# A change to a kernel

A Trainium2 kernel in Tile. Each change is traced through the code before it is run; then its result is given, and at the end why.

## The inputs

From the reference program:

~~~python
D_MODEL = 1024
BATCH = 1
SEQ = 512
DEPTH = 1
N_MEM = 256
EPS = 1e-6
D_FF = 2816
HG_HEADS = 4
HG_DK = 128
HG_DV = 128
HG_CHUNK = 64
HG_K = HG_HEADS * HG_DK
HG_V = HG_HEADS * HG_DV
HG_COLS = 2 * HG_K + 2 * HG_V
DIL_GROUPS = ((128, 1), (512, 4), (2048, 16))
DIL_HEADS = 4
DIL_DH = 128
DIL_W = DIL_HEADS * DIL_DH
DIL_COLS = len(DIL_GROUPS) * 3 * DIL_W
ALIBI_HEADS = len(DIL_GROUPS) * DIL_HEADS
MEM_HEADS = 4
MEM_DH = 128
MEM_W = MEM_HEADS * MEM_DH
N_BRANCH = 3
GATE_COLS = N_BRANCH * D_MODEL
SPLITS = (HG_K, 2 * HG_K, 2 * HG_K + HG_V, HG_COLS, HG_COLS + DIL_COLS, HG_COLS + DIL_COLS + MEM_W)
D_IN = HG_COLS + DIL_COLS + MEM_W + GATE_COLS
kernel_name = 'hybrid_hgrn2_dilated_alibi_macaron'
_drawn_inputs = setup_inputs
def setup_inputs(seed: int = 0) -> dict:
    key = jax.random.key(seed)
    ks = jax.random.split(key, 22)
    f32 = jnp.float32
    def w(k, shape, fan_in):
        return jax.random.normal(k, shape, f32) * (fan_in ** -0.5)
    def gain(k, n):
        return 1.0 + 0.05 * jax.random.normal(k, (DEPTH, n), f32)
    return {
        'x': jax.random.normal(ks[0], (BATCH, SEQ, D_MODEL), f32),
        'mem': jax.random.normal(ks[1], (BATCH, N_MEM, D_MODEL), f32),
        'ffn1_pre_w': gain(ks[2], D_MODEL),
        'ffn1_w_gu': w(ks[3], (DEPTH, D_MODEL, 2 * D_FF), D_MODEL),
        'ffn1_w_down': w(ks[4], (DEPTH, D_FF, D_MODEL), D_FF),
        'ffn1_post_w': gain(ks[5], D_MODEL),
        'mix_pre_w': gain(ks[6], D_MODEL),
        'w_in': w(ks[7], (DEPTH, D_MODEL, D_IN), D_MODEL),
        'b_gate': 0.01 * jax.random.normal(ks[8], (DEPTH, GATE_COLS), f32),
        'hg_lb_logits': 0.1 * jax.random.normal(ks[9], (DEPTH + 1, HG_K), f32),
        'hg_norm_w': gain(ks[10], HG_DV),
        'mem_norm_w': gain(ks[11], D_MODEL),
        'w_mem_kv': w(ks[12], (DEPTH, D_MODEL, 2 * MEM_W), D_MODEL),
        'w_br_hg': w(ks[13], (DEPTH, HG_V, D_MODEL), HG_V),
        'w_br_dil': w(ks[14], (DEPTH, DIL_W, D_MODEL), DIL_W),
        'w_br_mem': w(ks[15], (DEPTH, MEM_W, D_MODEL), MEM_W),
        'w_out': w(ks[16], (DEPTH, D_MODEL, D_MODEL), D_MODEL),
        'mix_post_w': gain(ks[17], D_MODEL),
        'ffn2_pre_w': gain(ks[18], D_MODEL),
        'ffn2_w_gu': w(ks[19], (DEPTH, D_MODEL, 2 * D_FF), D_MODEL),
        'ffn2_w_down': w(ks[20], (DEPTH, D_FF, D_MODEL), D_FF),
        'ffn2_post_w': gain(ks[21], D_MODEL),
    }
def setup_inputs(seed=0):
    import zlib
    import numpy as np
    out = dict(_drawn_inputs(seed))
    spreads = {}
    factors = {'b_gate': 8.0,
     'hg_lb_logits': 58.933,
     'mem_norm_w': 6.583,
     'ffn2_post_w': 3.481,
     'hg_norm_w': 8.0}
    for name, (base, spread) in spreads.items():
        noise = np.random.default_rng([zlib.crc32(name.encode()), seed]).standard_normal(out[name].shape)
        drawn = base * np.exp(spread * noise) if base else spread * noise
        out[name] = jnp.asarray(drawn.astype(out[name].dtype))
    for name, factor in factors.items():
        out[name] = (out[name] * factor).astype(out[name].dtype)
    return out
~~~

## The kernel

This version passes the check below.

~~~python
from contextlib import ExitStack
import concourse.bass as bass
import concourse.tile as tile
from concourse import mybir
from concourse.masks import make_identity
from concourse._compat import with_exitstack
F32 = mybir.dt.float32
F32R = mybir.dt.float32r
U32 = mybir.dt.uint32
AF = mybir.ActivationFunctionType
ALU = mybir.AluOpType
AX = mybir.AxisListType
PSUM = bass.MemoryType.PSUM
DRAM = bass.MemoryType.DRAM
P = 128
T = 512
NT = T // P
D = 1024
KD = D // P
DFF = 2816
NF = DFF // P
NMEM = 256
EPS = 1e-6
H = 4
SCALE = P ** -0.5
MASKED = 1.0e30
CHUNK = 64
NCH = T // CHUNK
C_HQ, C_HF, C_HI, C_HOG, C_DIL, C_MQ, C_GATE = 0, 512, 1024, 1536, 2048, 6656, 7168
NSLOT = 37
NW = 18
NSUM = 5
NST = 4
HT = T // 2
ORDER = ("hg0", "dv0", "prep", "hg1", "kv", "dil0", "mq0", "mq1", "dv1", "dil1", "b_hg", "b_mem", "b_dil")
CHUNKS1 = (2, 4, 4, 4, 4, 4)
CHUNKS2 = (2, 4, 4, 4, 4, 4)
LAT = dict(comb=2.0, mem0=1.0, mem1=8.0, mem2=1.5, hg=1.5, hgx=6.0, hg1=6.0, hg2=9.0, hg3=3.0, hg4=3.0, dil0=2.0, dil1=14.0, dil2=3.0,
           dil3=1.5, norm=8.0, mnorm=5.0, start=0.1, step=2.0, keep=2.0)
PLAN = dict(early1=2, plain1=3, early2=2, plain2=3)
HALVES = (slice(0, 512), slice(512, 1024))
class Layer:
    def __init__(self, ctx, tc):
        self.tc, self.nc = tc, tc.nc
        nc = self.nc
        pool = lambda n, b, **k: ctx.enter_context(tc.tile_pool(name=n, bufs=b, **k))
        self.const = pool("const", 1)
        self.wpool = pool("wpool", NW)
        self.stage = pool("stage", NST)
        self.res = pool("res", 1)
        self.slots = pool("slots", NSLOT)
        self.small = pool("small", 4)
        self.ps = pool("ps", 5, space=PSUM)
        self.px = pool("px", 3, space=PSUM)
        self.dram = pool("dram", 1, space=DRAM)
        self.ident = self.const.tile([P, P], F32, name="ident")
        make_identity(nc, self.ident)
        self.mhalf = self.const.tile([P, 4], F32, name="mhalf")
        nc.gpsimd.memset(self.mhalf, -0.5)
        self.xhi = [self.res.tile([P, 4, T], F32R, name=f"xhi{i}") for i in range(2)]
        self.xlo = [self.res.tile([P, 4, T], F32R, name=f"xlo{i}") for i in range(2)]
        self.uT = [(self.xhi[k // 4][:, k % 4, :], self.xlo[k // 4][:, k % 4, :]) for k in range(KD)]
        self.xc = {n: (self.res.tile([P, 4, HT], F32R, name=f"{n}hi"), self.res.tile([P, 4, HT], F32R, name=f"{n}lo"))
                   for n in ("t1", "t2", "t3", "t4")}
        q = lambda i, h: (self.xhi[i][:, :, h * HT:(h + 1) * HT], self.xlo[i][:, :, h * HT:(h + 1) * HT])
        self.xop = {1: q(0, 0), 2: q(1, 0), 3: q(1, 1), 4: self.xc["t4"], 5: self.xc["t1"], 6: self.xc["t2"], 7: self.xc["t3"]}
        self.n = 0
        self.t = 0.0
        self.tasks = []
        self.polling = False
        self.strict = False
    def spawn(self, gen):
        task = [0.0, gen, False]
        self.tasks.append(task)
        self.advance(task)
        return task
    def advance(self, task):
        outer, self.polling = self.polling, True
        try:
            task[0] = self.t + next(task[1])
        except StopIteration:
            task[2] = True
            self.tasks.remove(task)
        self.polling = outer
    def tick(self, us):
        self.t += us
        while not self.polling:
            due = [x for x in self.tasks if x[0] <= self.t]
            if not due:
                break
            self.advance(min(due, key=lambda x: x[0]))
    def need(self, *tasks):
        for task in tasks:
            while not task[2]:
                self.advance(task)
    def uid(self):
        self.n += 1
        return self.n
    def slot(self, shape=(P, T), dt=F32):
        return self.slots.tile(list(shape), dt, tag="slot", name=f"s{self.uid()}")
    def sm(self, n, tag):
        return self.small.tile([P, n], F32, tag=tag, name=f"{tag}_{self.uid()}")
    def psum(self, shape=(P, T)):
        return self.ps.tile(list(shape), F32, tag="ps", name=f"ps{self.uid()}")
    def paux(self, shape=(P, T)):
        return self.px.tile(list(shape), F32, tag="px", name=f"px{self.uid()}")
    def fetch(self, out, in_):
        ins = self.tc.keep_in_program_order(self.nc.sync.dma_start(out=out, in_=in_))
        if self.strict:
            self.anchor = ins.ins
    def bring(self, out, in_):
        if self.strict:
            self.fetch(out, in_)
            return
        with self.tc.issue_after(self.anchor):
            self.nc.sync.dma_start(out=out, in_=in_)
    def pin(self, ins):
        if self.strict:
            self.tc.keep_in_program_order(ins)
    def tt(self, out, a, b, op):
        self.pin(self.nc.vector.tensor_tensor(out=out, in0=a, in1=b, op=op))
    def split(self, hi, lo, src):
        self.pin(self.nc.scalar.activation(hi, src, AF.Copy))
        self.tt(lo, src, hi.bitcast(F32), ALU.subtract)
    def bcast_gain(self, w):
        g = [self.slot() for _ in range(2)]
        for hf in range(2):
            self.fetch(g[hf], w[HALVES[hf]].partition_broadcast(P))
        return g
    def square(self, src, hf, step):
        s = self.small.tile([P, 1], F32, tag=f"ss{hf}", bufs=8, name=f"ss{hf}_{self.uid()}")
        self.pin(self.nc.scalar.activation(self.slot(), src, AF.Square, scale=1.0 / (32.0 * step), accum_out=s))
        return s
    def rstd(self, ss, step):
        v, r = self.sm(1, "v"), self.sm(1, "r")
        self.pin(self.nc.vector.tensor_scalar(out=v, in0=ss[0], scalar1=ss[1], scalar2=EPS / (step * step), op0=ALU.add, op1=ALU.add))
        self.nc.gpsimd.tensor_tensor(out=r, in0=v, in1=self.mhalf[:, :1], op=ALU.pow)
        return r
    def normed(self, src, gain, lat, bank):
        r = self.rstd([self.square(src[hf], hf, 1.0) for hf in range(2)], 1.0)
        us = []
        for hf in range(2):
            u = self.slot()
            self.pin(self.nc.vector.scalar_tensor_tensor(out=u, in0=src[hf], scalar=r, in1=gain[hf], op0=ALU.mult, op1=ALU.mult))
            us.append(u)
        yield lat
        for hf, u in enumerate(us):
            pt = bank((P, 4, P))
            for k in range(4):
                self.transpose(pt[:, k, :], u[:, k * P:(k + 1) * P])
            yield pt
    def prenorm(self, src, gain, t, lat, raw):
        nc = self.nc
        ts = slice(t * P, (t + 1) * P)
        pts = []
        def keep(hf):
            raw[t, hf] = self.slot((P, 4, P))
            nc.scalar.copy(raw[t, hf], pts[hf])
        wait = self.strict and t < 2
        for x in self.normed(src, gain, lat, self.psum if self.strict and t == 1 else self.paux):
            if isinstance(x, float):
                yield x
                continue
            hf = len(pts)
            pts.append(x)
            self.split(self.xhi[hf][:, :, ts], self.xlo[hf][:, :, ts], x)
            if not wait and (t < 2 or hf == 0):
                keep(hf)
        if wait:
            def later():
                yield LAT['keep']
                keep(0)
                keep(1)
            self.spawn(later())
        if t < 2:
            return
        ts = slice((t - 2) * P, (t - 1) * P)
        x11, x21, x12 = raw[t - 2, 0], raw[t - 2, 1], raw[t, 0]
        t1, t2, t3 = self.slot((P, 4, P)), self.slot((P, 4, P)), self.slot((P, 4, P))
        self.tt(t1, x11, x12, ALU.subtract)
        nc.vector.scalar_tensor_tensor(out=t2, in0=t1, scalar=-1.0, in1=pts[1], op0=ALU.mult, op1=ALU.subtract)
        self.tt(t3, x12, pts[1], ALU.subtract)
        for n, x in (("t1", t1), ("t2", t2), ("t3", t3)):
            self.split(self.xc[n][0][:, :, ts], self.xc[n][1][:, :, ts], x)
            yield LAT['comb']
        self.tt(t3, x21, t2, ALU.add)
        self.split(self.xc["t4"][0][:, :, ts], self.xc["t4"][1][:, :, ts], t3)
    def postnorm(self, ss, y, h, step):
        r = self.rstd(ss, step)
        for hf in range(2):
            self.nc.vector.scalar_tensor_tensor(out=h[hf], in0=y[hf], scalar=r, in1=h[hf], op0=ALU.mult, op1=ALU.add)
    def load(self, w, r0, nr, c0, ncol):
        st = self.stage.tile([P, nr, ncol], F32, tag="st", name=f"st{self.uid()}")
        self.bring(st, w.rearrange("(k p) c -> p k c", p=P)[:, r0:r0 + nr, c0:c0 + ncol])
        return st
    def unit(self, shape, slot=False):
        if slot:
            return self.slot(shape, F32R)
        return self.wpool.tile(list(shape), F32R, tag="w", name=f"w{self.uid()}")
    def wsplit(self, src, slot=False):
        hi, lo = self.unit(src.shape, slot), self.unit(src.shape, slot)
        self.split(hi, lo, src)
        return hi, lo
    def wcol(self, st, slot=False):
        ws = [self.wsplit(st[:, 4 * i:4 * i + 4, :], slot) for i in range(2)]
        return [(ws[k // 4][0][:, k % 4, :], ws[k // 4][1][:, k % 4, :]) for k in range(KD)]
    def col_tiles(self, w, c0, n):
        for i in range(n):
            yield self.load(w, 0, KD, c0 + i * P, P)
    def rows(self, w, c0, ncol):
        out = []
        per = 512 // ncol
        for k in range(0, KD, 2 * per):
            st = self.load(w, k, 2 * per, c0, ncol)
            for j in range(0, 2 * per, per):
                hi, lo = self.wsplit(st[:, j:j + per, :])
                out += [(hi[:, i, :], lo[:, i, :]) for i in range(per)]
        return out
    def wops(self, w, c1, c2):
        st = self.load(w, 0, KD, c1, P)
        a11, a12 = st[:, 0:4, :], st[:, 4:8, :]
        a22 = self.stage.tile([P, 4, P], F32, tag="st2", bufs=2, name=f"sh{self.uid()}")
        quarter = lambda h: w.rearrange("(k p) c -> p k c", p=P)[:, 4 * h:4 * h + 4, c2:c2 + P]
        self.bring(a22, quarter(1))
        sums, ops = {}, {}
        def new_sum():
            return self.wpool.tile([P, 4, P], F32, tag="sum", bufs=NSUM, name=f"sum{self.uid()}")
        for n, x in (("s1", a22), ("s3", a11)):
            u = new_sum()
            self.bring(u, quarter(0))
            self.nc.gpsimd.dma_start(out=u, in_=x, accum_op=ALU.add)
            sums[n] = u
        def total(n):
            if n not in sums:
                a, b = {"s2": ("s1", a11), "s4": ("s2", a12)}[n]
                u = new_sum()
                self.tt(u, total(a), b, ALU.add)
                sums[n] = u
            return sums[n]
        def get(j):
            if j not in ops:
                if j == 6:
                    total("s4")
                ops[j] = self.wsplit({1: a11, 2: a12, 4: a22}.get(j) if j in (1, 2, 4) else total({3: "s4", 5: "s1", 6: "s2", 7: "s3"}[j]))
            return ops[j]
        return get
    def pairs(self, specs):
        ahead = None
        for x in specs:
            now, ahead = ahead, self.wops(*x)
            if now:
                yield now
        yield ahead
    def mm3(self, out, lhs, rhs, first, last):
        mm = self.nc.tensor.matmul
        mm(out, lhsT=lhs[0], rhs=rhs[0], start=first, stop=False)
        mm(out, lhsT=lhs[0], rhs=rhs[1], start=False, stop=False)
        mm(out, lhsT=lhs[1], rhs=rhs[0], start=False, stop=last)
        self.tick(3 * 0.2158 * out.shape[-1] / T)
    def mm(self, out, lhsT, rhs, start=True, stop=True, **k):
        self.nc.tensor.matmul(out, lhsT=lhsT, rhs=rhs, start=start, stop=stop, **k)
        self.tick(4 * 0.2158 * out.shape[-1] / T)
    def transpose(self, out, in_):
        self.nc.tensor.transpose(out, in_, self.ident)
        self.tick(0.1095)
    def product(self, out, ops, j, first=True):
        w, x = ops(j), self.xop[j]
        mm = self.nc.tensor.matmul
        for k in range(4):
            lh, ll, rh, rl = w[0][:, k, :], w[1][:, k, :], x[0][:, k, :], x[1][:, k, :]
            mm(out, lhsT=lh, rhs=rh, start=first and k == 0, stop=False, skip_group_check=True)
            mm(out, lhsT=lh, rhs=rl, start=False, stop=False, skip_group_check=True)
            mm(out, lhsT=ll, rhs=rh, start=False, stop=k == 3, skip_group_check=True)
            self.tick(3 * 0.1095)
    def pair(self, ops):
        nc = self.nc
        a, cp, cq = self.psum((P, HT)), self.slot(), self.slot()
        self.product(a, ops, 1)
        nc.scalar.copy(cp[:, :HT], a)
        u, v, p7 = cq[:, :HT], cp[:, HT:], cq[:, HT:]
        b = self.psum((P, HT))
        self.product(b, ops, 6)
        self.tt(u, cp[:, :HT], b, ALU.add)
        c = self.psum((P, HT))
        self.product(c, ops, 5)
        nc.scalar.copy(v, c)
        d = self.psum((P, HT))
        self.product(d, ops, 7)
        nc.scalar.copy(p7, d)
        self.tt(v, p7, v, ALU.subtract)
        self.product(a, ops, 2, False)
        self.product(c, ops, 3, False)
        self.product(d, ops, 4, False)
        return a, u, c, d, v
    def pair_out(self, r, o1, o2):
        a, u, c, d, v = r
        nc = self.nc
        for o, f in ((o1[0], lambda o, g: nc.scalar.copy(o, g(a))), (o1[1], lambda o, g: self.tt(o, g(u), g(c), ALU.add)),
                     (o2[0], lambda o, g: self.tt(o, g(d), g(u), ALU.subtract)), (o2[1], lambda o, g: self.tt(o, g(v), g(u), ALU.subtract))):
            if isinstance(o, tuple):
                f(*o)
            else:
                f(o, lambda x: x)
    def project2(self, ops):
        r = self.pair(ops)
        y1, y2 = self.slot(), self.slot()
        self.pair_out(r, (y1[:, :HT], y1[:, HT:]), (y2[:, :HT], y2[:, HT:]))
        return y1, y2
    def proj_T(self, out, w, x, cs):
        n = len(x)
        for k in range(n):
            self.mm3(out, w[k], (x[k][0][:, cs], x[k][1][:, cs]), k == 0, k == n - 1)
    def proj_N(self, out, x, ts, w):
        n = len(x)
        for k in range(n):
            self.mm3(out, (x[k][0][:, ts], x[k][1][:, ts]), w[k], k == 0, k == n - 1)
    def ffn(self, w_gu, w_down, w_post, ready, reload, after, chunks, early, plain):
        nc = self.nc
        y = [[self.slot() for _ in range(2)] for _ in range(NT)]
        gw = self.col_tiles(w_gu, 0, plain)
        uw = self.col_tiles(w_gu, DFF, plain)
        pairs = self.pairs([(w_gu, f * P, DFF + f * P) for f in range(plain, NF)])
        def swiglu(sg, su, act):
            nc.scalar.activation(sg, sg, AF.Silu)
            self.tt(sg, sg, su, ALU.mult)
            self.split(act[0], act[1], sg)
        def gu(ops, act):
            a, u, c, d, v = self.pair(ops)
            sg, su = self.slot(), self.slot()
            nc.scalar.copy(sg[:, :HT], a)
            self.tt(sg[:, HT:], u, c, ALU.add)
            self.tt(su[:, :HT], d, u, ALU.subtract)
            self.tt(su[:, HT:], v, u, ALU.subtract)
            swiglu(sg, su, act)
        def gu_plain(w, act, cs):
            n = cs.stop - cs.start
            pg, pu = self.psum((P, n)), self.psum((P, n))
            self.proj_T(pg, w[0], self.uT, cs)
            self.proj_T(pu, w[1], self.uT, cs)
            sg = self.slot((P, n))
            nc.scalar.activation(sg, pg, AF.Silu)
            self.tt(sg, sg, pu, ALU.mult)
            self.split(act[0][:, cs], act[1][:, cs], sg)
        def new_act():
            return self.slot(dt=F32R), self.slot(dt=F32R)
        def down_weights(f, hf):
            st = self.load(w_down, f, 2, hf * 512, 512)
            return [self.wsplit(st[:, j, :], slot=True) for j in range(2)]
        def down(t, hf, act, ws, first, bank=self.paux):
            acc = bank()
            self.proj_N(acc, act, slice(t * P, (t + 1) * P), ws)
            if first:
                nc.scalar.copy(y[t][hf], acc)
            else:
                self.tt(y[t][hf], y[t][hf], acc, ALU.add)
        tasks, heads = [ready[0]()], []
        for i in range(early):
            heads.append([[next(gw), next(uw)], new_act()])
            if i == 0:
                tasks.append(ready[1]())
        for i in range(early):
            for j in range(2):
                if i == 0:
                    self.need(tasks[0][j])
                heads[i][0][j] = self.wcol(heads[i][0][j], i >= 2)
        self.strict = False
        for i in range(2):
            self.need(*tasks[i])
            for w, act in heads:
                gu_plain(w, act, slice(i * HT, (i + 1) * HT))
        f0, before, ws = 0, None, []
        for n in chunks:
            act = []
            for j in range(n):
                if before and 2 * j % n == 0:
                    ws = []
                    for i in range(0, before[1], 2):
                        ws += down_weights(before[0] + i, 2 * j // n)
                if f0 + j < early:
                    act.append(heads[f0 + j][1])
                else:
                    act.append(new_act())
                    if f0 + j < plain:
                        gu_plain([self.wcol(next(g)) for g in (gw, uw)], act[-1], slice(0, T))
                    else:
                        gu(next(pairs), act[-1])
                if before:
                    for i in range(8 * j // n, 8 * (j + 1) // n):
                        down(i % NT, i // NT, before[2], ws, before[0] == 0)
            before = (f0, n, act)
            f0 += n
        ws = []
        for j in range(n):
            st = self.load(w_down, before[0] + j, 1, 0, D)
            ws.append([self.wsplit(st[:, 0, HALVES[hf]]) for hf in range(2)])
        h = reload()
        gain = self.bcast_gain(w_post)
        tasks = []
        for t in range(NT):
            for hf in range(2):
                down(t, hf, act, [w[hf] for w in ws], False, self.psum)
            ss = [self.square(y[t][hf], hf, 0.5) for hf in range(2)]
            for hf in range(2):
                self.tt(y[t][hf], y[t][hf], gain[hf], ALU.mult)
            self.postnorm(ss, y[t], h[t], 0.5)
            tasks.append(self.spawn(after(h, t)))
        return tasks
    def mem_prep(self, mem, w, mT):
        gain = self.bcast_gain(w)
        for t in range(2):
            ts = slice(t * P, (t + 1) * P)
            m = [self.slot() for _ in range(2)]
            for hf in range(2):
                self.fetch(m[hf], mem[ts, HALVES[hf]])
            hf = 0
            for x in self.normed(m, gain, LAT['mnorm'], self.paux):
                if isinstance(x, float):
                    yield x
                    continue
                for i in range(2):
                    hi, lo = mT[2 * hf + i]
                    self.split(hi[:, :, ts], lo[:, :, ts], x[:, 2 * i:2 * i + 2, :])
                hf += 1
    def mem_kv(self, mT, w_mem_kv):
        nc = self.nc
        x = [(mT[k // 2][0][:, k % 2, :], mT[k // 2][1][:, k % 2, :]) for k in range(KD)]
        mkT = [self.slot((P, 2, NMEM)) for _ in range(2)]
        for hd, st in enumerate(self.col_tiles(w_mem_kv, 0, H)):
            ps = self.psum((P, NMEM))
            self.proj_T(ps, self.wcol(st), x, slice(0, NMEM))
            nc.scalar.copy(mkT[hd // 2][:, hd % 2, :], ps)
        w = self.rows(w_mem_kv, 512, 512)
        mv = []
        for t in range(2):
            ps = self.psum()
            self.proj_N(ps, x, slice(t * P, (t + 1) * P), w)
            v = self.slot()
            nc.scalar.copy(v, ps)
            mv.append(v)
        return [mkT[hd // 2][:, hd % 2, :] for hd in range(H)], mv
    def mem_attention(self, hd, q, mkT, mv, out):
        nc = self.nc
        mx, nm, l = self.sm(4, "mmx"), self.sm(4, "mnm"), self.sm(4, "ml")
        p = [self.slot((P, 2, NMEM)) for _ in range(2)]
        yield LAT['mem0']
        for i in range(2):
            s = self.paux((P, 2, NMEM))
            for j in range(2):
                t = 2 * i + j
                self.mm(s[:, j, :], q[:, t * P:(t + 1) * P], mkT)
            two = slice(2 * i, 2 * i + 2)
            nc.vector.tensor_reduce(out=mx[:, two], in_=s, axis=AX.X, op=ALU.max)
            nc.vector.tensor_scalar(out=nm[:, two], in0=mx[:, two], scalar1=-SCALE, scalar2=None, op0=ALU.mult)
            for j in range(2):
                t = 2 * i + j
                nc.scalar.activation(p[i][:, j, :], s[:, j, :], AF.Exp, bias=nm[:, t:t + 1], scale=SCALE, accum_out=l[:, t:t + 1])
        nc.vector.reciprocal(l, l)
        for t in range(NT):
            pt = p[t // 2][:, t % 2, :]
            nc.vector.tensor_scalar(out=pt, in0=pt, scalar1=l[:, t:t + 1], scalar2=None, op0=ALU.mult)
        yield LAT['mem1']
        pT = []
        for kt in range(2):
            tp = self.paux((P, NT, P))
            for t in range(NT):
                self.transpose(tp[:, t, :], p[t // 2][:, t % 2, kt * P:(kt + 1) * P])
            s = self.slot()
            nc.scalar.copy(s, tp.rearrange("p a b -> p (a b)"))
            pT.append(s)
        yield LAT['mem2']
        po = self.paux()
        for kt in range(2):
            self.mm(po, mv[kt][:, hd * P:(hd + 1) * P], pT[kt], kt == 0, kt == 1)
        y = self.slot()
        nc.vector.tensor_copy(out=y, in_=po)
        out[hd] = y
    def hgrn(self, hp, f, q, og, vh, out):
        nc = self.nc
        heads = [2 * hp, 2 * hp + 1]
        ch = lambda x: x.rearrange("p (n c) -> p n c", c=CHUNK)
        full = [P, NCH, CHUNK]
        step = LAT['hg']
        qs = [self.slot() for _ in heads]
        for i in range(2):
            nc.scalar.activation(f[i], f[i], AF.Sigmoid)
            nc.scalar.activation(qs[i], q[i], AF.Sigmoid)
        for i in range(2):
            nc.scalar.activation(og[i], og[i], AF.Sigmoid)
        k = []
        for i, hd in enumerate(heads):
            lb, omlb = self.lb[:, hd:hd + 1], self.omlb[:, hd:hd + 1]
            yield step
            nc.vector.tensor_scalar(out=f[i], in0=f[i], scalar1=omlb, scalar2=lb, op0=ALU.mult, op1=ALU.add)
            k.append(self.slot())
            nc.vector.tensor_scalar(out=k[i], in0=f[i], scalar1=-1.0, scalar2=1.0, op0=ALU.mult, op1=ALU.add)
            self.tt(q[i], q[i], qs[i], ALU.mult)
        for i in range(2):
            nc.scalar.activation(f[i], f[i], AF.Ln)
        b, kd, qd, qe, kl, dec = [], [], [], [], [], []
        for i in range(2):
            yield step
            b.append(self.slot())
            nc.vector.tensor_tensor_scan(out=b[i], data0=self.reset, data1=f[i], initial=0.0, op0=ALU.mult, op1=ALU.add)
        for i in range(2):
            yield step
            ref = ch(b[i])[:, :, CHUNK // 2 - 1:CHUNK // 2]
            last = ch(b[i])[:, :, CHUNK - 1:CHUNK]
            kd.append(self.slot())
            kl.append(self.slot())
            self.tt(ch(kd[i]), ch(b[i]), ref.broadcast_to(full), ALU.subtract)
            self.tt(ch(kl[i]), last.broadcast_to(full), ch(b[i]), ALU.subtract)
            qd.append(self.slot())
            qe.append(self.slot())
            dec.append(self.sm(NCH, "dec"))
            nc.scalar.activation(qd[i], kd[i], AF.Exp)
            nc.scalar.activation(kd[i], kd[i], AF.Exp, scale=-1.0)
            nc.scalar.activation(kl[i], kl[i], AF.Exp)
            nc.scalar.activation(qe[i], b[i], AF.Exp)
            nc.scalar.activation(dec[i], last.rearrange("p n o -> p (n o)"), AF.Exp)
        for i in range(2):
            yield step
            self.tt(qd[i], qd[i], q[i], ALU.mult)
            self.tt(kd[i], kd[i], k[i], ALU.mult)
            yield step
            self.tt(kl[i], kl[i], k[i], ALU.mult)
            self.tt(qe[i], qe[i], q[i], ALU.mult)
        yield LAT['hgx']
        for i, hd in enumerate(heads):
            yield from self.hgrn_out(hd, kd[i], qd[i], kl[i], qe[i], dec[i], og[i], vh)
            out[hd] = og[i]
    def hgrn_out(self, hd, kd, qd, kl, qe, dec, og, vh):
        nc = self.nc
        hs = slice(hd * P, (hd + 1) * P)
        sc = self.slot((P, NT, P))
        nc.gpsimd.memset(sc, 0.0)
        pss = self.paux((P, NT, P))
        for i in range(NT):
            ts = slice(i * P, (i + 1) * P)
            self.mm(pss[:, i, :], kd[:, ts], qd[:, ts])
        nc.vector.copy_predicated(sc, self.hmask.unsqueeze(1).broadcast_to([P, NT, P]), pss)
        tp = self.paux((P, NT, P))
        for i in range(NT):
            self.transpose(tp[:, i, :], kl[:, i * P:(i + 1) * P])
        kln = self.slot((P, NT, P))
        nc.scalar.copy(kln, tp)
        yield LAT['hg1']
        st = [self.slot((P, 4, P)) for _ in range(2)]
        state = [st[n // 4][:, n % 4, :] for n in range(NCH - 1)]
        pkv = [self.paux((P, NT, P)) for _ in range(2)]
        for n in range(NCH - 1):
            rs = slice((n % 2) * CHUNK, (n % 2) * CHUNK + CHUNK)
            self.mm(pkv[n % 2][:, n // 2, :], kln[rs, n // 2, :], vh[n // 2][rs, hs])
        for n in range(NCH - 1):
            kv = pkv[n % 2][:, n // 2, :]
            if n == 0:
                nc.vector.tensor_copy(out=state[0], in_=kv)
            else:
                nc.vector.scalar_tensor_tensor(out=state[n], in0=state[n - 1], scalar=dec[:, n:n + 1], in1=kv, op0=ALU.mult, op1=ALU.add)
        yield LAT['hg2']
        po = self.paux((P, NT, P))
        for i in range(NT):
            self.mm(po[:, i, :], sc[:, i, :], vh[i][:, hs], True, False, skip_group_check=True)
            for s in range(2):
                n = 2 * i + s
                if n > 0:
                    rs = slice(s * CHUNK, (s + 1) * CHUNK)
                    self.mm(po[rs, i, :], qe[:, n * CHUNK:(n + 1) * CHUNK], state[n - 1], False, True, skip_group_check=True)
        sq = self.slot((P, NT, P))
        nc.scalar.activation(sq, po, AF.Square)
        ss, r = self.sm(NT, "hss"), self.sm(NT, "hr")
        nc.vector.tensor_reduce(out=ss, in_=sq, axis=AX.X, op=ALU.add)
        nc.vector.tensor_scalar(out=ss, in0=ss, scalar1=1.0 / P, scalar2=EPS, op0=ALU.mult, op1=ALU.add)
        nc.gpsimd.tensor_tensor(out=r, in0=ss, in1=self.mhalf, op=ALU.pow)
        yield LAT['hg3']
        self.tt(sq, po, r.unsqueeze(2).broadcast_to([P, NT, P]), ALU.mult)
        yield LAT['hg4']
        tp = self.paux((P, NT, P))
        for i in range(NT):
            self.transpose(tp[:, i, :], sq[:, i, :])
        nc.vector.scalar_tensor_tensor(out=og, in0=tp.rearrange("p a b -> p (a b)"), scalar=self.hgw, in1=og, op0=ALU.mult, op1=ALU.mult)
    def dil_scores(self, nb, g, q, k, s, st):
        nc = self.nc
        yield LAT['dil0']
        if g == 0:
            for j in range(NT):
                lo = max(0, j - 1) * P
                n = (j + 1) * P - lo
                sp = self.paux((P, n))
                self.mm(sp, q[:, j * P:(j + 1) * P], k[:, lo:lo + n])
                out = s[j // 2][:, j % 2, :, :].rearrange("p a b -> p (a b)")[:, 2 * P - n:]
                nc.vector.tensor_tensor_reduce(out=out, in0=sp, in1=nb[:, 2 * P - n:2 * P], scale=1.0, scalar=-3.0e38,
                                               op0=ALU.add, op1=ALU.max, accum_out=st[:, j, 0:1])
        else:
            sp = self.paux((P, 4, P))
            for a in range(4):
                self.mm(sp[:, a, :], q[:, a, :], k[:, a, :])
            nb = nb[:, (g + 1) * P:(g + 2) * P].unsqueeze(1).broadcast_to([P, 2, P])
            for i in range(2):
                self.tt(s[i][:, :, g - 1, :], sp[:, 2 * i:2 * i + 2, :], nb, ALU.add)
    def dil_values(self, hd, s0, s12, st0, st1, v, out):
        nc = self.nc
        hs = slice((hd % 2) * P, (hd % 2) * P + P)
        for i in range(2):
            nc.vector.tensor_reduce(out=st1[:, 2 * i:2 * i + 2, 0:1], in_=s12[i].rearrange("p a g b -> p a (g b)"), axis=AX.X, op=ALU.max)
        def block(s, i):
            b = s[i // 2][:, i % 2, :, :].rearrange("p a b -> p (a b)")
            return b[:, P:] if (s is s0 and i == 0) else b
        for s, st in ((s0, st0), (s12, st1)):
            nm = self.sm(4, "nm")
            nc.vector.tensor_scalar(out=nm, in0=st[:, :, 0], scalar1=-SCALE, scalar2=None, op0=ALU.mult)
            for i in range(4):
                b = block(s, i)
                nc.scalar.activation(b, b, AF.Exp, bias=nm[:, i:i + 1], scale=SCALE, accum_out=st[:, i, 1:2])
        x0 = self.dram.tile([T, 2], F32, tag=f"x0_{hd}", name=f"x0_{hd}")
        x1 = self.dram.tile([T, 2], F32, tag=f"x1_{hd}", name=f"x1_{hd}")
        nc.gpsimd.dma_start(out=x0.rearrange("(j p) c -> p j c", p=P), in_=st0)
        nc.gpsimd.dma_start(out=x1.rearrange("(p a) c -> p a c", a=4), in_=st1)
        ot0 = self.small.tile([P, 4, 2], F32, tag="ot0", name=f"ot0_{hd}")
        ot1 = self.small.tile([P, 4, 2], F32, tag="ot1", name=f"ot1_{hd}")
        nc.gpsimd.dma_start(out=ot0, in_=x1.rearrange("(j p) c -> p j c", p=P))
        nc.gpsimd.dma_start(out=ot1, in_=x0.rearrange("(p a) c -> p a c", a=4))
        yield LAT['dil1']
        for s, own, oth in ((s0, st0, ot0), (s12, st1, ot1)):
            mm, c = self.sm(4, "mm"), self.sm(4, "c")
            wt = self.small.tile([P, 2, 4], F32, tag="wt", name=f"wt{self.uid()}")
            self.tt(mm, own[:, :, 0], oth[:, :, 0], ALU.max)
            self.tt(wt[:, 0, :], own[:, :, 0], mm, ALU.subtract)
            self.tt(wt[:, 1, :], oth[:, :, 0], mm, ALU.subtract)
            nc.scalar.activation(wt, wt, AF.Exp, scale=SCALE)
            self.tt(mm, wt[:, 0, :], own[:, :, 1], ALU.mult)
            self.tt(c, wt[:, 1, :], oth[:, :, 1], ALU.mult)
            self.tt(mm, mm, c, ALU.add)
            nc.vector.reciprocal(mm, mm)
            self.tt(c, mm, wt[:, 0, :], ALU.mult)
            for i in range(4):
                b = block(s, i)
                nc.vector.tensor_scalar(out=b, in0=b, scalar1=c[:, i:i + 1], scalar2=None, op0=ALU.mult)
        yield LAT['dil2']
        y = self.slot()
        for s in (s0, s12):
            pTs = []
            for i in range(2):
                tp = self.paux((P, 4, P))
                lo = 1 if (s is s0 and i == 0) else 0
                for j in range(lo, 4):
                    self.transpose(tp[:, j, :], s[i][:, j // 2, j % 2, :])
                pT = self.slot((P, 4, P))
                if s is s0:
                    nc.scalar.copy(pT[:, lo:, :], tp[:, lo:, :])
                else:
                    nc.vector.tensor_copy(out=pT, in_=tp)
                pTs.append(pT)
            yield LAT['dil3']
            po = self.paux((P, 4, P))
            for b in range(4):
                pT, j = pTs[b // 2], 2 * (b % 2)
                if s is s0:
                    pairs = [(v[0][b - 1], pT[:, j, :])] if b > 0 else []
                    pairs.append((v[0][b], pT[:, j + 1, :]))
                else:
                    pairs = [(v[1][b], pT[:, j, :]), (v[2][b], pT[:, j + 1, :])]
                for n, (vv, pp) in enumerate(pairs):
                    self.mm(po[:, b, :], vv[:, hs], pp, n == 0, n == len(pairs) - 1)
            if s is s0:
                nc.scalar.copy(y, po.rearrange("p a b -> p (a b)"))
            else:
                yv = y.rearrange("p (s a) -> p s a", a=4)
                self.tt(yv, yv, po.rearrange("p a s -> p s a"), ALU.add)
        out[hd] = y
    def params(self, b_gate, lb_logits, hg_norm_w):
        nc = self.nc
        rows = self.slot((P, P))
        nc.gpsimd.memset(rows, 0.0)
        self.fetch(rows[0:24, :], b_gate.rearrange("(c p) -> c p", p=P))
        self.fetch(rows[24:32, :], lb_logits.rearrange("r (h p) -> (r h) p", p=P))
        self.fetch(rows[32:33, :], hg_norm_w.unsqueeze(0))
        pt = self.paux((P, P))
        self.transpose(pt, rows)
        pc = self.const.tile([P, 40], F32, name="pcols")
        nc.vector.tensor_copy(out=pc, in_=pt[:, :40])
        self.bg, self.hgw = pc[:, 0:24], pc[:, 32:33]
        l0, l1 = pc[:, 24:28], pc[:, 28:32]
        lbm = self.const.tile([P, 4], F32, name="lbm")
        self.lb = self.const.tile([P, 4], F32, name="lb")
        self.omlb = self.const.tile([P, 4], F32, name="omlb")
        self.tt(lbm, l0, l1, ALU.max)
        self.tt(l0, l0, lbm, ALU.subtract)
        self.tt(l1, l1, lbm, ALU.subtract)
        nc.scalar.activation(pc[:, 24:32], pc[:, 24:32], AF.Exp)
        self.tt(lbm, l0, l1, ALU.add)
        nc.vector.reciprocal(lbm, lbm)
        self.tt(self.lb, l0, lbm, ALU.mult)
        nc.vector.tensor_scalar(out=self.omlb, in0=self.lb, scalar1=-1.0, scalar2=1.0, op0=ALU.mult, op1=ALU.add)
    def values(self, w_in, c0, ncol, perm, ready=None):
        w = self.rows(w_in, c0, ncol)
        out = []
        for t in range(NT):
            if ready:
                self.need(ready[t])
            ts = slice(t, T, 4) if perm else slice(t * P, (t + 1) * P)
            ps = self.psum((P, ncol))
            self.proj_N(ps, self.uT, ts, w)
            per = 512 // ncol
            if t % per == 0:
                v = self.slot((P, per, ncol))
            self.nc.scalar.copy(v[:, t % per, :], ps)
            out.append(v[:, t % per, :])
        return out
    def branch(self, b, y, w_in, w_br, z, last):
        nc = self.nc
        ysp = []
        for k in range(4):
            hi, lo = self.slot(dt=F32R), self.slot(dt=F32R)
            self.split(hi, lo, y[k])
            ysp.append((hi, lo))
        c = C_GATE + b * D
        pairs = self.pairs([(w_in, c + d * P, c + d * P + P) for d in range(0, KD, 2)])
        out = []
        for d in range(KD):
            if d % 2 == 0:
                gates = self.project2(next(pairs))
                st = self.load(w_br, 0, 4, d * P, 256)
            bw = self.wsplit(st[:, :, (d % 2) * P:(d % 2) * P + P])
            pb = self.psum()
            self.proj_T(pb, [(bw[0][:, k, :], bw[1][:, k, :]) for k in range(4)], ysp, slice(0, T))
            g = gates[d % 2]
            nc.scalar.activation(g, g, AF.Sigmoid, bias=self.bg[:, b * KD + d:b * KD + d + 1])
            self.tt(g, g, pb, ALU.mult)
            if z is not None:
                self.tt(g, g, z[d], ALU.add)
            if last:
                hi, lo = self.slot(dt=F32R), self.slot(dt=F32R)
                self.split(hi, lo, g)
                g = (hi, lo)
            out.append(g)
        return out
    def mixing(self, a, ready, nbias):
        nc = self.nc
        w_in = a["w_in"][0]
        y_hg, y_mem, y_dil = [None] * H, [None] * H, [None] * H
        t_hg, t_mem, t_dil = [], [], []
        def hgrn_pair(hp):
            f, q, o = [self.project2(x) for x in self.pairs([(w_in, c + 2 * hp * P, c + 2 * hp * P + P) for c in (C_HF, C_HQ, C_HOG)])]
            t_hg.append(self.spawn(self.hgrn(hp, f, q, o, vh, y_hg)))
        def dil_values(hp):
            return [self.values(w_in, C_DIL + g * 1536 + 1024 + hp * 256, 256, g > 0) for g in range(3)]
        def dil_pair(hp, v):
            heads = []
            for i in range(2):
                hd = 2 * hp + i
                nb = self.slot()
                self.fetch(nb, nbias[:, hd, :])
                s0 = [self.slot((P, 2, 2, P)) for _ in range(2)]
                s12 = [self.slot((P, 2, 2, P)) for _ in range(2)]
                st0 = self.small.tile([P, 4, 2], F32, tag="st0", name=f"st0_{hd}")
                st1 = self.small.tile([P, 4, 2], F32, tag="st1", name=f"st1_{hd}")
                heads.append((hd, nb, s0, s12, st0, st1))
            scores = [[], []]
            pairs = self.pairs([(w_in, c, c + 512) for c in (C_DIL + g * 1536 + (2 * hp + i) * P for g in range(3) for i in range(2))])
            for g in range(3):
                for i, (hd, nb, s0, s12, st0, st1) in enumerate(heads):
                    if g == 0:
                        q, k = self.project2(next(pairs))
                    else:
                        q, k = self.slot((P, 4, P)), self.slot((P, 4, P))
                        perm = lambda x: x.rearrange("p (s a) -> p a s", a=4)
                        views = lambda x: [(x[:, :, h * 64:(h + 1) * 64], perm) for h in range(2)]
                        self.pair_out(self.pair(next(pairs)), views(q), views(k))
                    scores[i].append(self.spawn(self.dil_scores(nb, g, q, k, s0 if g == 0 else s12, st0)))
            for i, (hd, nb, s0, s12, st0, st1) in enumerate(heads):
                self.need(*scores[i])
                t_dil.append(self.spawn(self.dil_values(hd, s0, s12, st0, st1, v, y_dil)))
        vh = self.values(w_in, C_HI, 512, False, ready)
        self.reset = self.slot()
        nc.gpsimd.memset(self.reset, 1.0)
        nc.gpsimd.memset(self.reset.rearrange("p (n c) -> p n c", c=CHUNK)[:, :, 0:1], 0.0)
        got, z = {}, None
        for n, step in enumerate(ORDER):
            if step in ("hg0", "hg1"):
                hgrn_pair(int(step[2]))
            elif step in ("dv0", "dv1"):
                got[step] = dil_values(int(step[2]))
            elif step in ("dil0", "dil1"):
                dil_pair(int(step[3]), got["dv" + step[3]])
            elif step == "prep":
                mT = [(self.slot((P, 2, NMEM), F32R), self.slot((P, 2, NMEM), F32R)) for _ in range(4)]
                prep = self.spawn(self.mem_prep(a["mem"][0], a["mem_norm_w"][0], mT))
            elif step == "kv":
                self.need(prep)
                mkT, mv = self.mem_kv(mT, a["w_mem_kv"][0])
            elif step in ("mq0", "mq1"):
                hp = int(step[2])
                mq = self.pairs([(w_in, C_MQ + hp * 2 * P, C_MQ + hp * 2 * P + P)])
                for i, q in enumerate(self.project2(next(mq))):
                    hd = 2 * hp + i
                    t_mem.append(self.spawn(self.mem_attention(hd, q, mkT[hd], mv, y_mem)))
            else:
                b, y, tasks, w = {"b_hg": (0, y_hg, t_hg, "w_br_hg"), "b_mem": (2, y_mem, t_mem, "w_br_mem"), "b_dil": (1, y_dil, t_dil, "w_br_dil")}[step]
                self.need(*tasks)
                z = self.branch(b, y, w_in, a[w][0], z, n == len(ORDER) - 1)
        return z
    def out_proj(self, z, w_out, w_post, reload, after):
        nc = self.nc
        y, ss = [[None, None] for _ in range(NT)], [[None, None] for _ in range(NT)]
        tasks = []
        gain = self.bcast_gain(w_post)
        for hf in range(2):
            w = self.rows(w_out, hf * 512, 512)
            if hf == 1:
                h = reload()
            for t in range(NT):
                ps = self.psum()
                self.proj_N(ps, z, slice(t * P, (t + 1) * P), w)
                ss[t][hf] = self.square(ps, hf, 1.0)
                y[t][hf] = self.slot()
                self.tt(y[t][hf], ps, gain[hf], ALU.mult)
                if hf == 1:
                    self.postnorm(ss[t], y[t], h[t], 1.0)
                    tasks.append(self.spawn(after(h, t)))
        return tasks
_INS = ['x', 'mem', 'ffn1_pre_w', 'ffn1_w_gu', 'ffn1_w_down', 'ffn1_post_w', 'mix_pre_w', 'w_in', 'b_gate', 'hg_lb_logits',
        'hg_norm_w', 'mem_norm_w', 'w_mem_kv', 'w_br_hg', 'w_br_dil', 'w_br_mem', 'w_out', 'mix_post_w', 'ffn2_pre_w',
        'ffn2_w_gu', 'ffn2_w_down', 'ffn2_post_w']
_OUTS = [((1, T, D), 'float32')]
@with_exitstack
def layer_kernel(ctx, tc, a, nbias, hmask, out):
    nc = tc.nc
    L = Layer(ctx, tc)
    x = a["x"][0]
    gpre, raw = [], {}
    L.strict = True
    def load_x(t):
        h = [L.slot() for _ in range(2)]
        for hf in range(2):
            L.fetch(h[hf], x[t * P:(t + 1) * P, HALVES[hf]])
        return h
    def first():
        hs = [load_x(t) for t in range(2)]
        gpre.extend(L.bcast_gain(a["ffn1_pre_w"][0]))
        return [L.spawn(L.prenorm(hs[t], gpre, t, 0.0, raw)) for t in range(2)]
    def second():
        def task(h, t):
            yield LAT['start']
            yield from L.prenorm(h, gpre, t, LAT['step'], raw)
        return [L.spawn(task(load_x(t), t)) for t in range(2, NT)]
    def prepare():
        yield 100.0
        L.hmask = L.const.tile([P, P], U32, name="hmask")
        L.fetch(L.hmask, hmask)
        L.params(a["b_gate"][0], a["hg_lb_logits"], a["hg_norm_w"][0])
    L.spawn(prepare())
    def spill(name):
        return [[L.dram.tile([P, T], F32, tag=f"{name}{t}{hf}", name=f"{name}{t}{hf}") for hf in range(2)] for t in range(NT)]
    def reload(src):
        def go():
            h = [[L.slot() for _ in range(2)] for _ in range(NT)]
            for t in range(NT):
                for hf in range(2):
                    L.fetch(h[t][hf], src(t, hf))
            return h
        return go
    def follow(dest, w):
        gain, raw = [], {}
        def after(h, t):
            if t == 0:
                gain.extend(L.bcast_gain(w))
            for hf in range(2):
                nc.sync.dma_start(out=dest[t][hf], in_=h[t][hf])
            return L.prenorm(h[t], gain, t, LAT['norm'], raw)
        return after
    def store(h, t):
        for hf in range(2):
            nc.sync.dma_start(out=out[0, t * P:(t + 1) * P, HALVES[hf]], in_=h[t][hf])
        return iter(())
    h1, h2 = spill("h1"), spill("h2")
    ready = L.ffn(a["ffn1_w_gu"][0], a["ffn1_w_down"][0], a["ffn1_post_w"][0], [first, second],
                  reload(lambda t, hf: x[t * P:(t + 1) * P, HALVES[hf]]), follow(h1, a["mix_pre_w"][0]), CHUNKS1, PLAN['early1'], PLAN['plain1'])
    z = L.mixing(a, ready, nbias)
    ready = L.out_proj(z, a["w_out"][0], a["mix_post_w"][0], reload(lambda t, hf: h1[t][hf]), follow(h2, a["ffn2_pre_w"][0]))
    L.ffn(a["ffn2_w_gu"][0], a["ffn2_w_down"][0], a["ffn2_post_w"][0], [lambda: ready[:2], lambda: ready[2:]], reload(lambda t, hf: h2[t][hf]), store, CHUNKS2, PLAN['early2'], PLAN['plain2'])
def constants():
    import numpy as np
    slopes = 2.0 ** (-8.0 * np.arange(1, 13) / 12)
    q, k = np.arange(P)[:, None], np.arange(P)[None, :]
    nb = np.empty((P, H, T), np.float32)
    for hd in range(H):
        d0 = P + q - np.arange(2 * P)[None, :]
        nb[:, hd, :2 * P] = np.where((d0 >= 0) & (d0 <= P), -slopes[hd] * d0 / SCALE, -MASKED)
        d = 4.0 * (q - k)
        nb[:, hd, 2 * P:3 * P] = np.where(q >= k, -slopes[4 + hd] * d / SCALE, -MASKED)
        nb[:, hd, 3 * P:] = np.where((q >= k) & ((q - k) % 4 == 0), -slopes[8 + hd] * d / SCALE, -MASKED)
    hm = ((q <= k) & (q // CHUNK == k // CHUNK)).astype(np.uint32)
    return nb, hm
def kernel(**inputs):
    import numpy as _np
    import concourse.bacc as _bacc
    import concourse.tile as _tile
    from concourse import mybir as _mybir
    from concourse.bass_utils import run_bass_kernel_spmd as _run
    nc = _bacc.Bacc("TRN2", target_bir_lowering=False, num_devices=1)
    arrays, args = {}, {}
    def give(name, arr):
        arr = _np.ascontiguousarray(arr)
        arrays[f"in_{name}_dram"] = arr
        return nc.dram_tensor(f"in_{name}_dram", arr.shape, _mybir.dt.from_np(arr.dtype), kind="ExternalInput").ap()
    for name in _INS:
        args[name] = give(name, inputs[name])
    nbias, hmask = constants()
    nbias, hmask = give("nbias", nbias), give("hmask", hmask)
    out = nc.dram_tensor("out_0_dram", _OUTS[0][0], _mybir.dt.float32, kind="ExternalOutput").ap()
    with _tile.TileContext(nc) as tc:
        layer_kernel(tc, args, nbias, hmask, out)
    r = _run(nc, [arrays], core_ids=[0])
    return r.results[0]["out_0_dram"]
~~~

## The check

Each version is built for the chip and then run in the instruction-level simulator with its race detector on. The run must end, and the outputs must be finite and agree with the reference within bounds. A version can fail by a data race, a semaphore race, a deadlock, NaN or inf, wrong values, a read of memory that it has not written, or a refusal by the build. The simulator fills memory that was never written with NaN and refuses most reads of bytes that still belong to an earlier tile. Tile gives a tile its slot at its first write; tiles of one tag take their slots in the order in which the code first writes them, while other ready work may be reordered; a deadlock over slots is found when the kernel is built.

## Change 1, to the kernel above

~~~diff
--- before.py
+++ after.py
@@ -129,7 +129,7 @@
         return g
     def square(self, src, hf, step):
         s = self.small.tile([P, 1], F32, tag=f"ss{hf}", bufs=8, name=f"ss{hf}_{self.uid()}")
-        self.pin(self.nc.scalar.activation(self.slot(), src, AF.Square, scale=1.0 / (32.0 * step), accum_out=s))
+        self.pin(self.nc.scalar.activation(self.slot(src.shape), src, AF.Square, scale=1.0 / (32.0 * step), accum_out=s))
         return s
     def rstd(self, ss, step):
         v, r = self.sm(1, "v"), self.sm(1, "r")
@@ -185,10 +185,10 @@
             yield LAT['comb']
         self.tt(t3, x21, t2, ALU.add)
         self.split(self.xc["t4"][0][:, :, ts], self.xc["t4"][1][:, :, ts], t3)
-    def postnorm(self, ss, y, h, step):
-        r = self.rstd(ss, step)
+    def postnorm(self, r, y, h, parts=(slice(0, 512),)):
         for hf in range(2):
-            self.nc.vector.scalar_tensor_tensor(out=h[hf], in0=y[hf], scalar=r, in1=h[hf], op0=ALU.mult, op1=ALU.add)
+            for cs in parts:
+                self.nc.vector.scalar_tensor_tensor(out=h[hf][:, cs], in0=y[hf][:, cs], scalar=r, in1=h[hf][:, cs], op0=ALU.mult, op1=ALU.add)
     def load(self, w, r0, nr, c0, ncol):
         st = self.stage.tile([P, nr, ncol], F32, tag="st", name=f"st{self.uid()}")
         self.bring(st, w.rearrange("(k p) c -> p k c", p=P)[:, r0:r0 + nr, c0:c0 + ncol])
@@ -346,13 +346,13 @@
         def down_weights(f, hf):
             st = self.load(w_down, f, 2, hf * 512, 512)
             return [self.wsplit(st[:, j, :], slot=True) for j in range(2)]
-        def down(t, hf, act, ws, first, bank=self.paux):
-            acc = bank()
-            self.proj_N(acc, act, slice(t * P, (t + 1) * P), ws)
+        def down(t, hf, act, ws, first, bank=self.paux, cs=slice(0, 512)):
+            acc = bank((P, cs.stop - cs.start))
+            self.proj_N(acc, act, slice(t * P, (t + 1) * P), [(w[0][:, cs], w[1][:, cs]) for w in ws])
             if first:
                 nc.scalar.copy(y[t][hf], acc)
             else:
-                self.tt(y[t][hf], y[t][hf], acc, ALU.add)
+                self.tt(y[t][hf][:, cs], y[t][hf][:, cs], acc, ALU.add)
         tasks, heads = [ready[0]()], []
         for i in range(early):
             heads.append([[next(gw), next(uw)], new_act()])
@@ -397,12 +397,19 @@
         gain = self.bcast_gain(w_post)
         tasks = []
         for t in range(NT):
+            whole, parts = slice(0, 512), (slice(0, 256), slice(256, 512))
+            ss = []
             for hf in range(2):
-                down(t, hf, act, [w[hf] for w in ws], False, self.psum)
-            ss = [self.square(y[t][hf], hf, 0.5) for hf in range(2)]
-            for hf in range(2):
-                self.tt(y[t][hf], y[t][hf], gain[hf], ALU.mult)
-            self.postnorm(ss, y[t], h[t], 0.5)
+                for cs in parts if hf == 1 and t == NT - 1 else (whole,):
+                    down(t, hf, act, [w[hf] for w in ws], False, self.psum, cs)
+                    ss.append(self.square(y[t][hf][:, cs], len(ss), 0.5))
+                    if len(ss) == 3:
+                        self.tt(ss[1], ss[0], ss[1], ALU.add)
+                        del ss[0]
+            self.tt(y[t][0], y[t][0], gain[0], ALU.mult)
+            r = self.rstd(ss, 0.5)
+            self.tt(y[t][1], y[t][1], gain[1], ALU.mult)
+            self.postnorm(r, y[t], h[t], parts if t == NT - 1 else (whole,))
             tasks.append(self.spawn(after(h, t)))
         return tasks
     def mem_prep(self, mem, w, mT):
@@ -674,6 +681,7 @@
         self.fetch(rows[0:24, :], b_gate.rearrange("(c p) -> c p", p=P))
         self.fetch(rows[24:32, :], lb_logits.rearrange("r (h p) -> (r h) p", p=P))
         self.fetch(rows[32:33, :], hg_norm_w.unsqueeze(0))
+        yield 20.0
         pt = self.paux((P, P))
         self.transpose(pt, rows)
         pc = self.const.tile([P, 40], F32, name="pcols")
@@ -815,7 +823,7 @@
                 y[t][hf] = self.slot()
                 self.tt(y[t][hf], ps, gain[hf], ALU.mult)
                 if hf == 1:
-                    self.postnorm(ss[t], y[t], h[t], 1.0)
+                    self.postnorm(self.rstd(ss[t], 1.0), y[t], h[t])
                     tasks.append(self.spawn(after(h, t)))
         return tasks
 _INS = ['x', 'mem', 'ffn1_pre_w', 'ffn1_w_gu', 'ffn1_w_down', 'ffn1_post_w', 'mix_pre_w', 'w_in', 'b_gate', 'hg_lb_logits',
@@ -847,7 +855,7 @@
         yield 100.0
         L.hmask = L.const.tile([P, P], U32, name="hmask")
         L.fetch(L.hmask, hmask)
-        L.params(a["b_gate"][0], a["hg_lb_logits"], a["hg_norm_w"][0])
+        yield from L.params(a["b_gate"][0], a["hg_lb_logits"], a["hg_norm_w"][0])
     L.spawn(prepare())
     def spill(name):
         return [[L.dram.tile([P, T], F32, tag=f"{name}{t}{hf}", name=f"{name}{t}{hf}") for hf in range(2)] for t in range(NT)]
@@ -869,8 +877,9 @@
             return L.prenorm(h[t], gain, t, LAT['norm'], raw)
         return after
     def store(h, t):
-        for hf in range(2):
-            nc.sync.dma_start(out=out[0, t * P:(t + 1) * P, HALVES[hf]], in_=h[t][hf])
+        n = 256 if t == NT - 1 else 512
+        for c in range(0, D, n):
+            nc.sync.dma_start(out=out[0, t * P:(t + 1) * P, c:c + n], in_=h[t][c // 512][:, c % 512:c % 512 + n])
         return iter(())
     h1, h2 = spill("h1"), spill("h2")
     ready = L.ffn(a["ffn1_w_gu"][0], a["ffn1_w_down"][0], a["ffn1_post_w"][0], [first, second],
~~~

### Trace

**Step 1. Hunks in the diff's order.**
- `square`: the discarded output becomes `self.slot(src.shape)`; tag `slot`.
- `postnorm`: takes a finished `r`, and loops over column `parts`.
- `down`: gains `cs`; the PSUM tile is `(P, cs.stop - cs.start)`, and weight columns and `y` are sliced.
- `ffn` tail: the last token tile's second half runs as two 256-column parts. Partial squares are folded, and `square` receives `len(ss)` as its index, which forms the tag `ss{hf}` in `small`.
- `params`: yields 20.0 between the fetches into `rows` and the transpose; `prepare` uses `yield from`.
- `out_proj`: passes `self.rstd(ss[t], 1.0)`.
- `store`: the last tile is stored in four 256-column DMAs.

**Step 2. Shapes in `square`.** Callers pass `[128, 512]` or, new, `[128, 256]`. The output then has the input's shape. `slot` applies `list(shape)`, and tag `slot` stays at its 2048-byte maximum. Nothing goes wrong there.

**Step 3. `down` with and without `cs`.** Chunk calls leave `cs=slice(0, 512)`, so `bank((P, 512))` is the earlier tile and `w[0][:, cs]` is the full width. With `first` the copy fills all of `y[t][hf]`; only full-width calls have `first`, because the tail passes False. In the tail with t=3, hf=1, the parts are 0:256 and 256:512. Each PSUM tile is one bank, with its own `start` at k=0 and `stop` at k=3. Two tiles in two banks share no written-bits. The operands are SBUF stationary and moving, the moving one 256 columns wide, which is legal.

**Step 4. Do the folded squares give the same sum?** For t=0, hf=0 uses index 0 and hf=1 uses index 1, so the list has two entries. For t=3 the list grows as follows: hf=0 gives index 0; hf=1 part 0 gives index 1; hf=1 part 1 gives index 2. At length 3, `self.tt(ss[1], ss[0], ss[1], ALU.add)` followed by `del ss[0]` leaves [ss0+ss1, ss2]. `rstd` adds both and `EPS / 0.25`. With scale 1/16 this is 4·(mean+eps), and its power −0.5 is half the reciprocal norm, as before. The values agree.

**Step 5. Is `y` scaled before its square is read?** The squares of both halves are issued before `self.tt(y[t][0], y[t][0], gain[0], ALU.mult)`. Tile tracks the write-after-read. `y[t][1]` is scaled after `rstd` and before `postnorm`. Parts 0:256 and 256:512 cover each half for t=3. `parts` holds real slices and `(whole,)` is a tuple. Closed by `in0=y[hf][:, cs]`.

**Step 6. The tag made by `len(ss)`.** The third index produces `tag="ss2"`. Until now the calls used hf 0 or 1, so only `ss0` and `ss1` existed. The tag has `bufs=8`, so eight slots are added to `small`. Each [P, 1] F32 tile is 4 bytes, padded to 32 bytes per partition. The growth is 8·32 = 256 bytes. Is SBUF close enough to full for this to matter?

**Step 7. The space in bytes per partition.**
- `slots`: 37·2048 = 75776.
- `wpool`: tag `w` 18·2048 = 36864; tag `sum` 5·2048 = 10240. Running total 122880.
- `stage`: `st` 4·4096 = 16384; `st2` 2·2048 = 4096. Running total 143360.
- `res`: four tiles of 4·512·4 = 8192, so 32768; eight `xc` tiles of 4·256·4 = 4096, so 32768. Running total 208896.
- `const`: ident 512, hmask 512, pcols 160, and mhalf, lbm, lb, omlb at 32 each = 128. That is 1312. Running total 210208.
- `small` before: four-buffer tags v, r, mmx, mnm, ml, dec, hss, hr, st0, st1, nm, ot0, ot1, mm, c, wt are 16 tags, 64 tiles. `ss0` and `ss1` add 16 tiles. 80·32 = 2560. Running total 212768.

The Trainium skill's SBUF page gives 224 KiB active less 16 KiB of descriptor scratch, about 208 KiB, which is 212992 bytes. The earlier code leaves 224 bytes. With `ss2` the total is 213024, which is 32 bytes over.

**Step 8. Are those numbers firm?** `dec` is 8 floats, st0/st1/ot0/ot1 are 4·2 floats and `wt` is 2·4 floats: each is exactly 32 bytes. No other tag shrinks: the `self.slot(src.shape)` tile shares a tag sized by its largest member, and `ss0`/`ss1` keep 8 buffers. Any constant the builder itself keeps in SBUF would only reduce the spare bytes. The result rests on the 32-byte padding and on all eight buffers being reserved for a tag that is used once per FFN. The pool reserves `bufs` slots per tag, so the shortfall stands.

**Step 9. `params` split by a yield.** `rows` stays live for 20 µs of estimated time in FFN 1. In a four-column chunk the live slots at `su` are y 8, earlier act 8, new act 6, down weights 8, and cp, cq, sg, su 4, for 34 in all. With `rows` it is 35 of 37. No slot cycle follows. `self.lb`, `self.hgw` and `self.bg` are assigned at about 120 µs; they are first needed in `hgrn` and `branch`, after the whole of FFN 1. `yield from` drives the generator, so the body runs.

**Step 10. `out_proj` and `store`.** `self.rstd(ss[t], 1.0)` has both squares, and `postnorm` defaults to one full slice. For t=3, `range(0, 1024, 256)` gives c = 0, 256, 512, 768: h[3][0] columns 0 and 256, then h[3][1] columns 0 and 256. The output is covered once. For the other tiles n=512 gives c = 0 and 512.

**Step 11. Forecast.** The arithmetic, the order of accesses and the slot use hold together. The one finding is the new `ss2` tag, whose 256 bytes meet 224 spare bytes. It would be met at the build, before any simulation. The remaining doubt is the exact limit and rounding, since the margin is only 32 bytes. The forecast is a refusal for lack of SBUF space.

Verdict before the run: the build refuses it (chance of passing: 35 in 100).

### Result

The version was refused by the build.

~~~text
ValueError: Not enough space for pool "small" with 2.75 kb per partition, max_allocated=0 in MemoryType.SB. There was 2.5625 kb per partition left
  Pool allocated at kernel.py:46
  line 921, in kernel: layer_kernel(tc, args, nbias, hmask, out)
~~~

## Trying a fix

Steps 6 and 7 found it. Pool "small" asks for 2.75 kb (2816 bytes, with `ss2`), and 2.5625 kb (2624) was left: 192 over, not 32. Passing `hf` instead of `len(ss)` returns the third square to `ss1`, restoring 2560 bytes and keeping both halves' parts.

~~~diff
--- before.py
+++ after.py
@@ -403,5 +403,5 @@
                 for cs in parts if hf == 1 and t == NT - 1 else (whole,):
                     down(t, hf, act, [w[hf] for w in ws], False, self.psum, cs)
-                    ss.append(self.square(y[t][hf][:, cs], len(ss), 0.5))
+                    ss.append(self.square(y[t][hf][:, cs], hf, 0.5))
                     if len(ss) == 3:
                         self.tt(ss[1], ss[0], ss[1], ALU.add)
~~~

The pool returns to 80 buffers of 32 bytes, 2560 against 2624 left. The two partial squares of the last token tile are separate `ss1` tiles with unique names, and eight buffers hold both until the fold and `rstd`. The remaining risk is a fault that the allocation error hid, chiefly `rows` holding a slot across the new yield, where step 10's neighbour, step 9, counts 35 of 37. A pass is likely. Chance of passing: 88 in 100.

The patched version passed the check.

The run confirms that the pool fits again with `ss1` serving both parts, and that the longer life of `rows` and the split tail pass the check; the patched version was not run on a chip. The patch cures the fault for the check and gives up no part of the change and no overlap. The other callers of `square` pass 0 or 1, so no second place needs mending. No hunk was tested alone.

## Why change 1 failed

The deciding rule is that each tag of an SBUF pool reserves its own `bufs` slots, each padded to 32 bytes per partition, however few tiles use it. The code gives the tags and their `bufs`, and the message's 2816 bytes are exactly 88 buffers of 32 bytes. Before the change `square` received only 0 or 1 as its index, so no third tag could arise, and the pool fitted with 64 bytes to spare.

On a chip. The build refuses this version, so no program exists and nothing reaches a chip.

The trace in hindsight. The forecast was right. Steps 6 to 8 decided it, and the total for `small` was exact. Step 7 is false in "The earlier code leaves 224 bytes": the true spare is 64. It is also false in "32 bytes over": the version is 192 over. Step 11 repeats "224 spare bytes" and "only 32 bytes". By the trace's sum 2784 bytes would be left before `small`, 160 more than were; no printed line explains the difference, though step 8 allowed for such a builder constant. The result settles the padding and the room left for `small`, but it does not show what the other 160 bytes are. The patched version's pass bears out steps 3 to 5, 9 and 10 as far as the check reaches.

To carry over. When an index that is also part of a pool tag's name changes, list the values it can take, and charge each new tag with its full `bufs` times the padded tile size. Where SBUF is within a few hundred bytes of full, treat the hand-summed margin as an upper bound, because the builder may hold bytes that the kernel does not show.
